# Two transformer blocks with mixed attention, pooling, convolution and feed-forward layers

A Trainium2 kernel in Tile, and a series of changes to it. Each change is traced through the code, then its result is given.

The activations of 1024 tokens by 1024 features stay in SBUF as the high and low parts `AH` and `AL`, and `mm3` builds a product from three matmuls in a one-bank PSUM tile. Weights stream by DMA through `wraw` (two buffers per tag) and are split into `wh` and `wl` in `wsp` (four buffers per tag). In the second block the loop over `seq` issues `qk2`, `tr2` and `pv2` one iteration apart, while the generators of `plan` feed projections, pooling and the output projection in between. A norm gathers squares in a `SumSq`, sums them over partitions by the matmuls of `colsum`, and lets `spread` put the scale in a PSUM tile `r` that VectorE reads. Tile sets the semaphores, and tags, pools and their slots order the reuse of a buffer by a later tile.

## The inputs

The reference program's inputs, by name, type and shape:

~~~text
x: float32 [1, 1024, 1024]
c: float32 [1, 1024]
ctx: float32 [1, 256, 1024]
c_ctx: float32 [1024]
ada_w: float32 [1, 1024, 6144]
ada_b: float32 [1, 6144]
norm1_g: float32 [1, 1024]
norm2_g: float32 [1, 1024]
w_in: float32 [1, 1024, 2304]
w_fourier: float32 [1, 256, 256]
conv_dw_w: float32 [1, 31, 256]
conv_dw_b: float32 [1, 256]
conv_norm_g: float32 [1, 256]
conv_norm_b: float32 [1, 256]
conv_pw_w: float32 [1, 256, 256]
conv_pw_b: float32 [1, 256]
na_rpb: float32 [1, 8, 15, 31]
w_out: float32 [1, 1024, 1024]
mlp_w1: float32 [1, 1024, 4096]
mlp_w2: float32 [1, 4096, 1024]
final_norm_g: float32 [1024]
c_2: float32 [1, 1024]
positions_2: int32 [1, 1024]
w_ada_2: float32 [1, 1024, 6144]
b_ada_2: float32 [1, 6144]
g_pre_mix_2: float32 [1, 1024]
g_post_mix_2: float32 [1, 1024]
g_pre_ffn_2: float32 [1, 1024]
g_post_ffn_2: float32 [1, 1024]
w_in_2: float32 [1, 1024, 2560]
w_pool_2: float32 [1, 4, 64, 64]
b_pool_2: float32 [1, 4, 64]
pool_scale_2: float32 [1, 256]
w_out_2: float32 [1, 512, 1024]
w_up_2: float32 [1, 1024, 5632]
conv_w_2: float32 [1, 3, 2816]
conv_b_2: float32 [1, 2816]
w_down_2: float32 [1, 2816, 1024]
~~~

## The kernel

This version passes the check below. Parts that the changes do not touch are left out, as marked.

~~~python
from contextlib import ExitStack
import numpy as np
import concourse.bass as bass
import concourse.tile as tile
from concourse import mybir
F32 = mybir.dt.float32
F32R = mybir.dt.float32r
I32 = mybir.dt.int32
AF = mybir.ActivationFunctionType
ALU = mybir.AluOpType
AX = mybir.AxisListType
PSUM = bass.MemoryType.PSUM
DRAM = bass.MemoryType.DRAM
P = 128
S = 1024
D = 1024
KT = 8
H = 512
NCTX = 256
RPB_PAD = 256
RPB_HEAD = 1088
VECS = [
# ... lines 23 to 27 left out
VOFF = {}
# ... lines 29 to 32 left out
NV = _o
NC = 776
def _cols(a):
    a = np.asarray(a)
    return np.ascontiguousarray(a.reshape(-1, P).T)
def _tw(w):
    k, m = w.shape
    return np.ascontiguousarray(
        w.reshape(k // P, P, m // P, P).transpose(2, 1, 0, 3).reshape(m // P, P, k)
    )
def _nw(w, cols):
    k, m = w.shape
    a = w.reshape(k // 256, 2, P, m // cols, cols).transpose(3, 0, 2, 1, 4)
    return np.ascontiguousarray(a.reshape(m // cols, k // 256, P, 2 * cols))
def _kw(w, kc, mc):
    k, m = w.shape
    a = w.reshape(k // (kc * P), kc, P, m // mc, mc).transpose(0, 3, 2, 1, 4)
    return np.ascontiguousarray(a.reshape(k // (kc * P), m // mc, P, kc * mc))
def shape_constants():
# ... lines 52 to 85 left out
    cst = np.concatenate([np.eye(P), blk[0], blk[1], m2a, m2b, np.tile(invf, (P, 1))], axis=1)
# ... lines 87 to 138 left out
def body(tc, A, stop=99, dbg=None):
    with ExitStack() as es:
        _body(tc, tc.nc, A, es, stop, dbg or {})
def _body(tc, nc, A, es, stop, dbg):
    def pool(name, bufs=1, space=None, side=None, st=None):
        kw = {}
        if space is not None:
            kw["space"] = space
        if side is not None:
            kw["side"] = side
        if space is not DRAM:
            kw["reuse_waits"] = "tile"
        return (st or es).enter_context(tc.tile_pool(name=name, bufs=bufs, **kw))
    E = {}
    def mmt():
        return E["mm"].tile([P, H], F32, tag="mm", name="mm")
    def auxt():
        return E["aux"].tile([P, H], F32, tag=E["auxtag"], name="aux")
    def banks(st, n_mm, n_aux):
        E["mm"] = pool("psmm", bufs=n_mm, space=PSUM, st=st)
        E["aux"] = pool("psaux", bufs=n_aux, space=PSUM, st=st) if n_aux else E["mm"]
        E["auxtag"] = "aux" if n_aux else "mm"
# ... lines 161 to 166 left out
    def f(t):
        return t.bitcast(F32)
    def flat(t):
        n = len(t.shape) - 1
        names = " ".join("abcde"[:n])
        return t.rearrange(f"p {names} -> p ({names})") if n > 1 else t
# ... lines 173 to 177 left out
    vec = const.tile([P, NV], F32, name="vec")
    dma(vec, A["vec"])
    def V(name):
        o, w = VOFF[name]
        return vec[:, o:o + w]
    AH = acts.tile([P, KT, S], F32R, name="AH")
    AL = acts.tile([P, KT, S], F32R, name="AL")
    def atile(k, h):
        return AH[:, k, h * H:(h + 1) * H], AL[:, k, h * H:(h + 1) * H]
    def half(h, ks=range(KT)):
        return [atile(k, h) for k in ks]
    cst = const.tile([P, NC], F32, name="cst")
    ident = cst[:, 0:P]
    ones = const.tile([P, P], F32, name="ones")
    dve.memset(ones, 1.0)
    ones_c = const.tile([P, P], F32, name="ones_c")
# ... lines 194 to 196 left out
    col_d = const.tile([P, 1], F32, name="col_d")
    dve.memset(col_d, 1.0 / D)
    mod = const.tile([P, 48], F32, name="mod")
    modc = const.tile([P, 16], F32, name="modc")
    mod2 = const.tile([P, 48], F32, name="mod2")
    cs = const.tile([P, 3, KT], F32, name="cs")
    for j, n in enumerate(("c", "c_ctx", "c_2")):
        act(cs[:, j], V(n), AF.Silu)
    def split(h, l, r, lo=None):
        pl.tensor_scalar(out=h, in0=r, scalar1=1.0, scalar2=0.0, op0=ALU.mult, op1=ALU.add)
        (lo or E["lo"]).tensor_tensor(out=l, in0=r, in1=f(h), op=ALU.subtract)
    E["lo"] = pl
    class Weights:
        def __init__(self, st, bufs_raw=3, bufs=4):
            self.raw = pool("wraw", bufs=bufs_raw, st=st)
            self.sp = pool("wsp", bufs=bufs, st=st)
        def load(self, src, width=1024, lo=None):
            r = self.raw.tile([P, width], F32, tag="wr", name="wr")
            dma(r, src)
            h = self.sp.tile([P, width], F32R, tag="wh", name="wh")
            l = self.sp.tile([P, width], F32R, tag="wl", name="wl")
            split(h, l, r, lo)
            return h, l
    W = Weights(es, 2, 4)
    def mm3(ps, wh, wl, xh, xl, start, stop_):
        mm(ps, wh, xh, start=start, stop=False)
        mm(ps, wh, xl, start=False, stop=False)
        E["last"] = mm(ps, wl, xh, start=False, stop=stop_)
    def mods_acc(src, g, v, wpool, apool=None):
        accs = [(apool or stg).tile([P, H], F32, tag=z, name="macc", bufs=2) for z in ("kh", "kl")]
        for kp in range(4):
            w = wpool.tile([P, 2, 512], F32, tag="wr", name="aw")
            dma(flat(w), src[g, kp])
            for j in range(2):
# ... lines 231 to 233 left out
                else:
                    dve.scalar_tensor_tensor(out=accs[j], in0=w[:, j], scalar=s, in1=accs[j],
                                             op0=ALU.mult, op1=ALU.add)
        pl.tensor_tensor(out=accs[0], in0=accs[0], in1=accs[1], op=ALU.add)
        return accs[0]
    def mods_red(acc, g, dst, bias):
        ps = auxt()
        for b in range(4):
            mm(ps[:, b:b + 1], acc[:, b * P:(b + 1) * P], one_col, start=True, stop=True)
        dve.tensor_tensor(out=dst[:, 4 * g:4 * g + 4], in0=ps[:, 0:4], in1=bias[:, 4 * g:4 * g + 4], op=ALU.add)
    def mods(src, g, v, dst, bias, wpool):
        mods_red(mods_acc(src, g, v, wpool), g, dst, bias)
    def mods_pair(src, g, v, wpool, apool, tags=("kh", "kl"), one=False, bufs=2):
        accs = [apool.tile([P, H], F32, tag=z, name="macc", bufs=bufs) for z in tags]
        for kp in range(4):
            w = wpool.tile([P, 2, 512], F32, tag="wr", name="aw")
            dma(flat(w), src[g, kp])
            for j in range(2):
                s = cs[:, v, 2 * kp + j:2 * kp + j + 1]
                a_ = accs[j % len(accs)]
                if kp == 0 and j < len(accs):
                    act(a_, w[:, j], AF.Copy, scale=s)
                elif j == 0 and not one:
                    dve.scalar_tensor_tensor(out=a_, in0=w[:, j], scalar=s, in1=a_, op0=ALU.mult, op1=ALU.add)
                else:
                    act(w[:, j], w[:, j], AF.Copy, scale=s)
                    pl.tensor_tensor(out=a_, in0=a_, in1=w[:, j], op=ALU.add)
            yield accs[0]
        if len(accs) == 2:
            dve.tensor_tensor(out=accs[0], in0=accs[0], in1=accs[1], op=ALU.add)
    def rstd_core(v, nb, ln=False):
        q = tmp.tile([P, 2, 4], F32, tag="rq", name="rq")
        y, t = q[:, 0, :nb], q[:, 1, :nb]
        if ln:
            act(t, v, AF.Ln)
            act(y, t, AF.Exp, scale=-0.5)
        else:
            act(t, v, AF.Sqrt)
            dve.reciprocal(out=y, in_=t)
        dve.scalar_tensor_tensor(out=t, in0=v, scalar=-0.5, in1=y, op0=ALU.mult, op1=ALU.mult)
        dve.tensor_tensor(out=t, in0=t, in1=y, op=ALU.mult)
        dve.scalar_tensor_tensor(out=y, in0=t, scalar=1.5, in1=y, op0=ALU.add, op1=ALU.mult)
        return y
    def spread(y, nb, w):
        dg = tmp.tile([P, H], F32, tag="t2", name="dg", bufs=3)
        for b in range(nb):
            dve.tensor_scalar(out=dg[:, b * P:(b + 1) * P], in0=ident, scalar1=y[:, b:b + 1], scalar2=None,
                              op0=ALU.mult)
        pr = auxt()[:, :w]
        i_ = mm(pr, ones, dg[:, :w], start=True, stop=True)
        return pr, i_
    def colsum(accs, col, w, eps):
        nb = w // P
        ps = auxt()
        for b in range(nb):
            for j, a_ in enumerate(accs):
                i_ = mm(ps[:, b:b + 1], a_[:, b * P:(b + 1) * P], col, start=(j == 0), stop=(j == len(accs) - 1))
        v = tmp.tile([P, 4], F32, tag="rv", name="rv")[:, :nb]
        dve.tensor_scalar(out=v, in0=ps[:, 0:nb], scalar1=eps, scalar2=None, op0=ALU.add)
        return v, nb, i_
    def rstd_of(accs, col, eps, w=H, ln=False):
        v, nb, _ = colsum(accs, col, w, eps)
        return spread(rstd_core(v, nb, ln), nb, w)[0]
    class SumSq:
        def __init__(self, w=H, tag="nacc", pool_=None, engs=(0,)):
            self.accs, self.kept = {}, []
            self.pool, self.tag = pool_ or tmp, tag
            self.n = 0
            self.w = w
            self.engs = engs
        def add(self, x, scale=None, keep=False):
            kw = {} if scale is None else {"scale": scale}
            e = self.engs[self.n % len(self.engs)]
            self.n += 1
            if e not in self.accs:
                self.accs[e] = self.pool.tile([P, H], F32, tag=f"{self.tag}{e}", name="acc")[:, :self.w]
                act(self.accs[e], x, AF.Square, **kw)
                return
            sq = tmp.tile([P, H], F32, tag="t2", name="nsq", bufs=3)[:, :self.w]
            act(sq, x, AF.Square, **kw)
            if keep:
                self.kept.append(sq)
            else:
                (dve, pl)[e].tensor_tensor(out=self.accs[e], in0=self.accs[e], in1=sq, op=ALU.add)
        def all(self):
            return list(self.accs.values()) + self.kept
    def modnorm(x, r, a, sh, hi, lo, w=H, alt=False):
        u = tmp.tile([P, H], F32, tag="t2", name="nu", bufs=3)[:, :w]
        dve.scalar_tensor_tensor(out=u, in0=x, scalar=a, in1=r, op0=ALU.mult, op1=ALU.mult)
        act(hi, u, AF.Identity, bias=sh)
        if alt:
            act(u, u, AF.Identity, bias=sh)
            pl.tensor_tensor(out=lo, in0=u, in1=f(hi), op=ALU.subtract)
        else:
            dve.scalar_tensor_tensor(out=lo, in0=u, scalar=sh, in1=f(hi), op0=ALU.add, op1=ALU.subtract)
    def scales(dst, m_, o, g):
        for k in range(KT):
            dve.scalar_tensor_tensor(out=dst[:, k:k + 1], in0=m_[:, o + k:o + k + 1], scalar=1.0,
                                     in1=g[:, k:k + 1], op0=ALU.add, op1=ALU.mult)
    def dbg_act(name, ks=range(KT), fix=None):
        if name in dbg:
            for h in range(2):
                for k in ks:
                    hi, lo = atile(k, h)
                    t = tmp.tile([P, H], F32, name="dt", tag="t2", bufs=3)
                    if fix and fix(k):
                        a_, b_ = fix(k)
                        dve.tensor_tensor(out=t.rearrange(*b_[0], **b_[1]), in0=f(hi).rearrange(*a_[0], **a_[1]),
                                          in1=f(lo).rearrange(*a_[0], **a_[1]), op=ALU.add)
                    else:
                        dve.tensor_tensor(out=t, in0=f(hi), in1=f(lo), op=ALU.add)
                    dma(dbg[name][k * P:(k + 1) * P, h * H:(h + 1) * H], t)
    KH = dram.tile([4, P, S], F32, name="KH")
    KL = dram.tile([4, P, S], F32, name="KL")
    QD = dram.tile([4, 2, 2, 64, S], F32, name="QD")
    KCH = dram.tile([4, P, NCTX], F32, name="KCH")
    KCL = dram.tile([4, P, NCTX], F32, name="KCL")
    VW = dram.tile([4, 4, P, 512], F32, name="VW")
    VC = dram.tile([2, P, 512], F32, name="VC")
    MH = dram.tile([8, P, S], F32, name="MH")
    ML = dram.tile([8, P, S], F32, name="ML")
    CSD = dram.tile([2, P, S], F32, name="CSD")
    UE = dram.tile([P, 2, 2, H], F32, name="UE")
    XS = dram.tile([KT, P, S], F32, name="XS")
    a1 = const.tile([P, 2, KT], F32, name="a1")
    def proj_t(wh, wl, xt, nk=KT, n=H):
        p_ = mmt()[:, :n]
        for k in range(nk):
            mm3(p_, wh[:, k * P:(k + 1) * P], wl[:, k * P:(k + 1) * P], xt[k][0], xt[k][1],
                k == 0, k == nk - 1)
        return p_
    def hilo():
        return (stg.tile([P, H], F32R, tag="kh", name="kh"), stg.tile([P, H], F32R, tag="kl", name="kl"))
    cos = const.tile([P, KT, 8], F32, name="cos")
    sin = const.tile([P, KT, 8], F32, name="sin")
    def rope_tables(rp):
        pi_ = rp.tile([P, KT], I32, name="posi")
        dma(pi_, A["pos"])
        pf = rp.tile([P, KT], F32, name="posf")
        dve.tensor_copy(out=pf, in_=pi_)
        invf = cst[:, 768:776]
        a_ = rp.tile([P, KT, 8], F32, name="ang")
# ... lines 376 to 383 left out
        k_ = rp.tile([P, KT, 8], F32, name="rk")
        ki = rp.tile([P, KT, 8], I32, name="rki")
        kr = rp.tile([P, KT, 8], F32R, name="rkr")
        kl = rp.tile([P, KT, 8], F32, name="rkl")
# ... lines 388 to 405 left out
    with ExitStack() as sa:
# ... lines 407 to 410 left out
        vp = cv.tile([P, 2, S + 30], F32, name="vp")
        dve.memset(vp[:, :, 0:15], 0.0)
        dve.memset(vp[:, :, S + 15:S + 30], 0.0)
        vc = cv.tile([P, 2, S], F32, name="vc")
        dw = V("conv_dw_w")
        def gate(ct, h, pg, pa):
            sg = stg.tile([P, H], F32, tag="kh", name="sg")
            act(sg, pg, AF.Sigmoid)
            dve.tensor_tensor(out=vp[:, ct, 15 + h * H:15 + (h + 1) * H], in0=pa, in1=sg, op=ALU.mult)
# ... lines 420 to 426 left out
        def ctx_red(gs):
            with tc.issue_after(E["last"].ins):
                for g in gs:
                    mods_red(cacc[g], g, modc, V("ada_b"))
        cm = ctx_mods()
        def scale1(v, m_, ks):
            k0, k1 = ks[0], ks[-1] + 1
            dve.scalar_tensor_tensor(out=a1[:, v, k0:k1], in0=m_[:, 8 + k0:8 + k1], scalar=1.0,
                                     in1=V("norm1_g")[:, k0:k1], op0=ALU.add, op1=ALU.mult)
        with ExitStack() as sx:
            xa = pool("xa", side="right", st=sx)
            aw = E["aw"] = pool("aw", bufs=5, side="right", st=sx)
            def norm1(h):
                xs = xa.tile([P, KT, H], F32, name=f"xs{h}")
# ... lines 441 to 447 left out
                return xs, ss
            def apply1(h, xs, r, ks):
                for k in ks:
                    modnorm(xs[:, k], r, a1[:, 0, k:k + 1], mod[:, k:k + 1], *atile(k, h), alt=h == 0 and k % 2)
# ... lines 452 to 483 left out
        hch = hcp.tile([P, KT, NCTX], F32R, name="hch")
        hcl = hcp.tile([P, KT, NCTX], F32R, name="hcl")
# ... lines 486 to 488 left out
        def q_proj(pr, ps=None):
            wq = W.load(A["w_in_t"][6 + pr])
            for h in range(2):
                p_ = ps.tile([P, H], F32, tag="fill", name="fill") if ps else mmt()
# ... lines 493 to 506 left out
        def u_proj(j):
            wu = W.load(A["w_in_t"][j])
            p0 = proj_t(*wu, half(0))
            u0 = tmp.tile([P, H], F32, tag="t2", name="u0", bufs=3)
# ... lines 511 to 513 left out
            for e in range(2):
                us = tmp.tile([P, H], F32, tag="t2", name="us", bufs=3)
# ... lines 516 to 528 left out
        wf = stg.tile([P, 2, 256], F32, tag="kh", name="wf")
# ... lines 530 to 539 left out
        def v_tile(t):
# ... lines 541 to 550 left out
            vs = stg.tile([P, H], F32, tag="kl", name="vs")
# ... lines 552 to 585 left out
        with tc.issue_after(last_v.ins):
            with ExitStack() as sx:
                cx = pool("cxp", side="right", st=sx).tile([P, KT, NCTX], F32, name="cx")
# ... lines 589 to 604 left out
        def conv_tail():
            pwr = stg.tile([P, 2, 256], F32, tag="kh", name="pwr")
            dma(pwr, A["conv_pw"].rearrange("m p k -> p m k"))
            pwh = po_.tile([P, 2, 256], F32R, name="pwh")
            pwl = po_.tile([P, 2, 256], F32R, name="pwl")
# ... lines 610 to 660 left out
        btile = b2a.tile([P, 6, 640], F32, name="btile")
        rowm = b2a.tile([P, 2, 12], F32, name="rowm")
        colm = b2a.tile([P, 3, 32], F32, name="colm")
# ... lines 664 to 675 left out
        def load_head(hd, b2):
            pr, e = divmod(hd, 2)
            rows = slice(64 * e, 64 * e + 64)
            qs = b2.tile([P, 8, P], F32R, tag=f"qs{hd % 2}", name="qs", bufs=1)
            ks = b2.tile([P, 16, 64], F32R, tag=f"ks{hd % 2}", name="ks", bufs=1)
            kl = b2.tile([64, 16, 64], F32R, tag=f"kl{hd % 2}", name="kl", bufs=1)
            vw = b2.tile([P, 4, 4, 64], F32, tag=f"vw{hd % 2}", name="vw", bufs=1)
# ... lines 683 to 687 left out
            kcs = b2.tile([P, NCTX], F32R, tag=f"kcs{hd % 2}", name="kcs", bufs=1)
            kcl = b2.tile([64, NCTX], F32R, tag=f"kcl{hd % 2}", name="kcl", bufs=1)
            vx = b2.tile([P, 2, 64], F32, tag=f"vx{hd % 2}", name="vx", bufs=1)
# ... lines 691 to 711 left out
        with sb:
            psm = pool("ps_b", space=PSUM, st=sb)
            b2 = pool("b2", bufs=2, st=sb)
            obank = psm.tile([P, H], F32, name="obank", bufs=1)
# ... lines 716 to 718 left out
            def qk(n):
# ... lines 720 to 724 left out
                s_ = psm.tile([P, 1024], F32, tag="s", name="s", bufs=3)
# ... lines 726 to 730 left out
                if n % 4 == 0:
                    den[n // 4] = b2.tile([P, 2, 4], F32, tag="den", name="den", bufs=3)
                d_ = den[n // 4][:, 0, n % 4:n % 4 + 1]
                st_ = b2.tile([P, 1], F32, tag="st", name="st", bufs=4)
                p_ = b2.tile([P, 640], F32, tag="pr", name="pr", bufs=3)
# ... lines 736 to 739 left out
            def tr(n):
                s_, p_, vw, vx = live[n]
                tp = s_[:, 256:896].rearrange("p (a b) -> p a b", a=5)
                pt = b2.tile([P, 5, P], F32, tag="pt", name="pt")
# ... lines 744 to 777 left out
            def ftile():
                return fbank.tile([P, H], F32, tag="fill", name="fill")
# ... lines 780 to 816 left out
            def fillers():
                for pr in (2, 3):
                    for _ in q_proj(pr, fbank):
                        yield 0.64
                yield from fourier()
            fill = fillers()
            need = 0.0
            on = b2.tile([P, 8, P], F32, name="on", bufs=1)
# ... lines 825 to 846 left out
    def mview(k, z):
        if k < 4:
            return z
        return z.rearrange("p (c b i) -> p b c i", c=4, b=8)
    if "mix" in dbg:
        for h in range(2):
            for k in range(KT):
                hi, lo = atile(k, h)
                t = tmp.tile([P, H], F32, name="dt", tag="t2", bufs=3)
                dve.tensor_tensor(out=t, in0=f(hi), in1=f(lo), op=ALU.add)
                d_ = dbg["mix"][k * P:(k + 1) * P, h * H:(h + 1) * H]
                t2 = tmp.tile([P, H], F32, name="dt", tag="t2", bufs=3)
# ... lines 859 to 865 left out
    def group(wt_pairs, acts_, nk, n=H):
        p_ = mmt()[:, :n]
        for i, (wh, wl) in enumerate(wt_pairs):
            mm3(p_, wh, wl, acts_[i][0], acts_[i][1], i == 0, i == nk - 1)
        return p_
    def tcols(w, k, m0=0):
        return [(w[0][:, i * P + m0:i * P + m0 + P], w[1][:, i * P + m0:i * P + m0 + P]) for i in range(k)]
    R1 = const.tile([P, 2, 4], F32, name="R1")
    a2 = const.tile([P, 2, KT], F32, name="a2")
# ... lines 875 to 877 left out
    XT = [xp.tile([P, 4, H], F32, tag=f"b{i}", name="XT") for i in range(4)]
    def X(h, k):
        return XT[2 * h + k // 4][:, k % 4]
# ... lines 881 to 883 left out
    with ExitStack() as sb:
        banks(sb, 6, 2)
        ct_ = pool("ctmp", st=sb)
        hh = pool("hh", bufs=9, st=sb)
        def norm2(h, ss):
            r = rstd_of(ss.all(), col_d, 1.0e-6)
            for k in range(KT):
                modnorm(X(h, k), r, a2[:, 0, k:k + 1], mod[:, 24 + k:25 + k], *atile(k, h))
# ... lines 892 to 916 left out
        def up1(ms):
            ws = [W.load(A["w1"][m]) for m in ms]
            for h in range(2):
                for m, w in zip(ms, ws):
                    p_ = group(tcols(w, KT), half(h), KT)
                    r = tmp.tile([P, H], F32, tag="t2", name="r", bufs=3)
                    act(r, p_, AF.Relu)
                    s = ct_.tile([P, H], F32, tag="hs", name="hs")
                    pl.tensor_tensor(out=s, in0=r, in1=r, op=ALU.mult)
                    a_ = hh.tile([P, H], F32R, tag="hh", name="hh")
                    b_ = hh.tile([P, H], F32R, tag="hl", name="hl")
# ... lines 928 to 942 left out
        def down_m(c, mp, w, h):
            for j in range(2):
                m = 2 * mp + j
                p_ = group([(w[0][:, k * 256 + j * P:k * 256 + (j + 1) * P],
                             w[1][:, k * 256 + j * P:k * 256 + (j + 1) * P]) for k in range(4)],
                           [hid[4 * c + k, h] for k in range(4)], 4)
                dve.scalar_tensor_tensor(out=X(h, m), in0=p_, scalar=mod[:, 40 + m:41 + m],
                                         in1=X(h, m), op0=ALU.mult, op1=ALU.add)
                if c == 7:
                    fsum[h][0].add(X(h, m))
                    fsum[h][1].add(X(h, m), scale=V("final_norm_g")[:, m:m + 1])
        fsum = [[SumSq(), SumSq(tag=f"nacc2{h}", pool_=ct_, engs=(1,))] for h in range(2)]
        def finish1(h):
            v1, nb, _ = colsum(fsum[h][0].all(), col_d, H, 1.0e-6)
            v2, _, _ = colsum(fsum[h][1].all(), col_d, H, 0.0)
            y1 = R1[:, h]
            dve.tensor_copy(out=y1, in_=rstd_core(v1, nb))
            t = tmp.tile([P, 4], F32, tag="rt", name="rt")
            dve.tensor_tensor(out=t, in0=v2, in1=y1, op=ALU.mult)
# ... lines 962 to 967 left out
            r1s[h] = stg.tile([P, H], F32, tag="kh", name="r1s")
# ... lines 969 to 998 left out
    OG = dram.tile([2, S, 264], F32, name="OG")
    a3 = const.tile([P, 3, KT], F32, name="a3")
    with ExitStack() as sd:
        qkv = pool("qkv", st=sd)
        d2 = pool("d2", bufs=2, st=sd)
        ps_ = sd.enter_context(ExitStack())
        banks(ps_, 3, 0)
        psd = pool("psd", bufs=3, space=PSUM, st=ps_)
        T = {}
        buf = {1: 0, 2: 1, 0: 0}
        place = {"v0": (xp, "b0"), "q1": (xp, "b1"), "k1": (xp, "b2"), "v1": (xp, "b3"),
                 "q0": (qkv, "q0"), "k0": (qkv, "k0")}
        def big(nm, shape, name):
            return place[nm][0].tile(shape, F32, tag=place[nm][1], name=name)
# ... lines 1013 to 1019 left out
        def keys(g, t):
            if g == 0 and t > 0:
                return slice((t - 1) * P, (t + 1) * P), 2
            if g == 1 and t > 3:
                return slice(t - 4, t - 4 + 4 * 255 + 1, 4), 2
            return tok(g, t), 1
# ... lines 1026 to 1037 left out
        def proj2(g, seq):
            wq = {}
            for n_, (w_, t) in enumerate(seq):
                if w_ not in wq:
                    wq[w_] = [W.load(A["w_qkv2"][kc, 3 * g + w_]) for kc in range(2)]
                    if len(wq) > 2:
                        wq.pop(next(iter(wq)))
                    nm = "qkv"[w_]
                    if (g, nm) not in T:
                        T[g, nm] = big(nm + str(buf[g]), [P, 2, S] if w_ < 2 else [P, KT, 256], nm + "T")
                p_ = mmt()[:, :256]
                for k in range(KT):
                    sl = tok(g, t) if w_ == 2 else slice(t * P, (t + 1) * P)
                    xh, xl = AH[:, k, sl], AL[:, k, sl]
                    wh, wl = (z[:, (k % 4) * 256:(k % 4 + 1) * 256] for z in wq[w_][k // 4])
                    mm(p_, xh, wh, start=(k == 0), stop=False)
                    mm(p_, xh, wl, start=False, stop=False)
                    mm(p_, xl, wh, start=False, stop=(k == KT - 1))
                if len(pend) > 1 or (pend and w_ == 2):
                    trans()
                if w_ == 2:
                    act(T[g, "v"][:, t], p_, AF.Copy)
                else:
                    nat = d2.tile([P, 4, 64], F32, tag="nat", name="nat", bufs=4)
                    act(flat(nat), p_, AF.Copy, scale=-0.125 if w_ == 0 else 1.0)
                    rt = d2.tile([P, 4, 4, 8], F32, tag="rt", name="rt")
                    cb = cos[:, t:t + 1, :].to_broadcast([P, 4, 8])
                    sb_ = sin[:, t:t + 1, :].to_broadcast([P, 4, 8])
                    t1, t2 = nat[:, :, 0:8], nat[:, :, 8:16]
                    pl.tensor_tensor(out=rt[:, 0], in0=t1, in1=cb, op=ALU.mult)
                    pl.tensor_tensor(out=rt[:, 1], in0=t2, in1=sb_, op=ALU.mult)
                    pl.tensor_tensor(out=rt[:, 2], in0=t2, in1=cb, op=ALU.mult)
                    pl.tensor_tensor(out=rt[:, 3], in0=t1, in1=sb_, op=ALU.mult)
                    pl.tensor_tensor(out=t1, in0=rt[:, 0], in1=rt[:, 1], op=ALU.subtract)
                    pl.tensor_tensor(out=t2, in0=rt[:, 2], in1=rt[:, 3], op=ALU.add)
                    pend.append((g, w_, t, nat))
                if n_ == len(seq) - 1:
                    while pend:
                        trans()
                yield
# ... lines 1078 to 1080 left out
        def qk2(n):
            g, t, j = n
            if j == 0:
                outs[g, t] = d2.tile([P, 4, 66], F32, tag="ot", name="ot", bufs=4)
            ot = outs[g, t]
            rows = slice(64 * (j % 2), 64 * (j % 2) + 64)
            ksl, nk = keys(g, t)
            w = nk * P
            s_ = psd.tile([P, 2, 256], F32, tag="s", name="s")
            mm(s_[:, 0, :w], T[g, "q"][rows, j // 2, tok(g, t)], T[g, "k"][rows, j // 2, ksl], start=True, stop=True)
            mask = cst[:, 640:768] if g == 2 else cst[:, 640 - w:640]
            p_ = d2.tile([P, 256], F32, tag="p", name="p", bufs=3)[:, :w]
            dve.tensor_tensor_reduce(out=p_, in0=s_[:, 0, :w], in1=mask, scale=1.0, scalar=3.0e38,
                                     op0=ALU.add, op1=ALU.min, accum_out=ot[:, j, 65:66])
            act(p_, p_, AF.Exp, bias=ot[:, j, 65:66], scale=-1.0, accum_out=ot[:, j, 64:65])
            live[n] = (s_, p_, nk)
        def tr2(n):
            g, t, j = n
            s_, p_, nk = live[n]
            w = nk * P
            pt = d2.tile([P, 2, P], F32, tag="pt", name="pt")
            for i in range(nk):
                nc.tensor.transpose(s_[:, 1, i * P:(i + 1) * P], p_[:, i * P:(i + 1) * P], ident)
            if j % 2:
                act(flat(pt)[:, :w], s_[:, 1, :w], AF.Copy)
            else:
                dve.tensor_copy(out=flat(pt)[:, :w], in_=s_[:, 1, :w])
            live[n] = (pt, nk)
        obs = {}
        def pv2(n):
            g, t, j = n
            pt, nk = live.pop(n)
            if j == 0:
                if g == 0:
                    og = []
                    for i in (1, 2):
                        z = d2.tile([P, 4, 66], F32, tag=f"og{i}", name="og")
                        dma(flat(z), OG[i - 1, t * P:(t + 1) * P, :])
                        og.append(z)
                    outs["m", t] = og
                obs[g, t] = psd.tile([P, 4, 64], F32, tag="o", name="o", bufs=2)
            o_ = obs[g, t]
            for i in range(nk):
                vt = t if i == nk - 1 else (t - 1 if g == 0 else t - 4)
                mm(o_[:, j], pt[:, i], T[g, "v"][:, vt, 64 * j:64 * j + 64], start=(i == 0), stop=(i == nk - 1))
            if j == 3:
                obs.pop((g, t))
                ot = outs.pop((g, t))
                act(ot[:, :, 0:64], o_, AF.Copy)
                if g > 0:
                    sl = tok(g, t)
                    st_ = sl.step or 1
                    dma(bass.AP(tensor=OG.tensor, offset=OG.offset + ((g - 1) * S + sl.start) * 264,
                                ap=[[st_ * 264, P], [1, 264]]), ot.rearrange("p a b -> p (a b)"))
                else:
                    merge(t, ot)
        def merge(t, ot):
            og = [ot] + outs.pop(("m", t))
            e_ = dve if t % 4 == 3 else pl
            q = d2.tile([P, 6, 4], F32, tag="mg", name="mg")
            M = q[:, 0:1]
# ... lines 1142 to 1148 left out
            s_ = d2.tile([P, 3, 4], F32, tag="mg2", name="mg2")
# ... lines 1150 to 1154 left out
            acc = d2.tile([P, 4, 64], F32, tag="macc2", name="macc2", bufs=3)
            for g in range(3):
# ... lines 1157 to 1160 left out
                if g:
                    e_.tensor_tensor(out=acc, in0=acc, in1=z, op=ALU.add)
            accs[t] = acc
        def merge_out(t):
            acc = accs.pop(t)
            tp = mmt()
            for j in range(2):
                nc.tensor.transpose(tp[:, j * P:(j + 1) * P], flat(acc)[:, j * P:(j + 1) * P], ident)
            src = tp[:, 0:256].rearrange("p (a b) -> p a b", a=2)
            act(AH[:, 2:4, t * P:(t + 1) * P], src, AF.Copy)
            dve.tensor_tensor(out=AL[:, 2:4, t * P:(t + 1) * P], in0=src, in1=f(AH[:, 2:4, t * P:(t + 1) * P]),
                              op=ALU.subtract)
        PB = {}
        def pool_u():
            u = PB["u"] = big("q1", [P, 2, S], "up")
            for ct in range(2):
                w = W.load(A["w_u2"][ct])
                for h in range(2):
                    p_ = group(tcols(w, KT), half(h), KT)
                    act(u[:, ct, h * H:(h + 1) * H], p_, AF.Copy)
                    yield
        def pool_mix():
            u = PB["u"]
            bc = PB["bc"] = big("k1", [P, 2, 2, S // 2], "bc").rearrange("p a b c -> p a (b c)")
            rc = d2.tile([P, 2, 16], F32, tag="rc", name="rc", bufs=1)
            dma(flat(rc), A["rcnt"])
            def dbl(dst, src, w, rows):
                pl.tensor_tensor(out=dst[rows, w:S], in0=src[rows, w:S], in1=src[rows, 0:S - w], op=ALU.add)
                act(dst[rows, 0:w], src[rows, 0:w], AF.Copy)
            full, top = slice(0, P), slice(64, P)
            B, C = bc[:, 0], bc[:, 1]
# ... lines 1192 to 1204 left out
        def pool_out():
            u = PB["u"]
            wp = d2.tile([P, 256], F32, tag="wp", name="wp", bufs=1)
            dma(wp, A["w_pool"])
            bs = d2.tile([P, 2], F32, tag="bs", name="bs", bufs=1)
            dve.tensor_tensor(out=bs, in0=V("b_pool_2"), in1=V("pool_scale_2"), op=ALU.mult)
            for h in range(2):
                for ct in range(2):
                    p_ = mmt()
                    mm(p_, wp[:, ct * P:(ct + 1) * P], u[:, ct, h * H:(h + 1) * H], start=True, stop=True)
                    y = tmp.tile([P, H], F32, tag="t2", name="yp", bufs=3)
                    act(y, p_, AF.Identity, scale=V("pool_scale_2")[:, ct:ct + 1], bias=bs[:, ct:ct + 1])
                    hi, lo = atile(ct, h)
                    split(hi, lo, y)
                    yield
        Y = {}
        ssq = {}
        def sub(h, w0, w, ks=range(KT)):
            return [[z[:, w0:w0 + w] for z in atile(k, h)] for k in ks]
        def w_out2(h, w0=0, w=H):
            if h == 0:
                PB["w"] = [W.load(A["w_out2"][0, mp]) for mp in range(4)]
            ws = PB["w"]
            if w0 == 0:
                Y[h] = [big(tg, [P, 4, H], "Y2") for tg in (("v1", "k1"), ("q1", "v0"))[h]]
            ss = ssq[h, w0] = SumSq(w, engs=(0, 1))
            for m in range(KT):
                wt = ws[m // 2]
                o_ = (m % 2) * P
                p_ = group([(wt[0][:, k * 256 + o_:k * 256 + o_ + P], wt[1][:, k * 256 + o_:k * 256 + o_ + P])
                            for k in range(4)], sub(h, w0, w, range(4)), 4, n=w)
                y = Y[h][m // 4][:, m % 4, w0:w0 + w]
                act(y, p_, AF.Copy)
                ss.add(y)
                yield
        def post(h, w0=0, w=H):
            sl = slice(h * H + w0, h * H + w0 + w)
            xst = [stg.tile([P, H], F32, tag=tg, name="xst")[:, :w] for tg in ("kh", "kl") for _ in range(2)]
            for k in range(4):
                dma(xst[k], XS[k, :, sl])
            r = rstd_of(ssq[h, w0].all(), col_d, 1.0e-6, w, ln=h == 0)
            yield
            s2 = SumSq(w, engs=(0, 1))
            ys = [Y[h][k // 4][:, k % 4, w0:w0 + w] for k in range(KT)]
            for k in range(KT):
                y = ys[k]
                dve.scalar_tensor_tensor(out=y, in0=y, scalar=a3[:, 1, k:k + 1], in1=r, op0=ALU.mult, op1=ALU.mult)
                (dve if k % 2 else pl).tensor_tensor(out=y, in0=y, in1=xst[k % 4], op=ALU.add)
                if k < 4:
                    dma(xst[k], XS[k + 4, :, sl])
                s2.add(y)
                dma_st(XS[k, :, sl], y)
                yield
            r = rstd_of(s2.all(), col_d, 1.0e-6, w)
            at = sub(h, w0, w)
            yield
            for k in range(KT):
                modnorm(ys[k], r, a3[:, 0, k:k + 1], mod2[:, 24 + k:25 + k], *at[k], w=w, alt=k % 2)
                yield
        def run(it):
            for _ in it:
                pass
        def chain(*its):
            for it in its:
                yield from it
        lo4, hi4 = range(4), range(4, 8)
        h0 = [(w_, t) for w_ in range(3) for t in lo4]
        h1 = [(w_, t) for w_ in (2, 1, 0) for t in hi4]
        run(proj2(1, h0))
        finish_x(1)
        def merges(ts):
            for t in ts:
                merge_out(t)
            yield
        def mix_now():
            pool_mix()
            yield
        seq = [(g, t, j) for g in (1, 2, 0) for t in range(KT) for j in range(4)]
        full = [(w_, t) for w_ in range(3) for t in range(KT)]
        scales(a3[:, 0], mod2, 32, V("g_pre_ffn_2"))
        dve.tensor_tensor(out=a3[:, 1], in0=mod2[:, 16:24], in1=V("g_post_mix_2"), op=ALU.mult)
        dve.tensor_tensor(out=a3[:, 2], in0=mod2[:, 40:48], in1=V("g_post_ffn_2"), op=ALU.mult)
        p0 = post(0)
        plan = [
            (0, 16, 12, proj2(1, h1)),
            (16, 32, 24, proj2(2, full)),
            (32, 64, 12, proj2(0, h0)),
            (64, 80, 17, chain(pool_u(), mix_now(), proj2(0, h1))),
            (82, 92, 13, chain(pool_out(), merges(lo4), w_out2(0))),
        ]
        w2a = w_out2(1, 0, 256)
        for i in range(len(seq) + 2):
            if i < len(seq):
                qk2(seq[i])
            if 0 <= i - 1 < len(seq):
                tr2(seq[i - 1])
            for a_, b_, n_, it in plan:
                if a_ <= i < b_:
                    for _ in range((i - a_ + 1) * n_ // (b_ - a_) - (i - a_) * n_ // (b_ - a_)):
                        next(it, None)
                    if i == b_ - 1:
                        run(it)
            if i == 91:
                run(merges((4, 5)))
            if i >= 98:
                next(w2a, None)
            if i >= 2:
                pv2(seq[i - 2])
            if i >= 97:
                next(p0, None)
        for _ in w2a:
            next(p0, None)
        run(merges((6, 7)))
        for nm, ks in (("pool", (0, 1)), ("attn2", (2, 3))):
            if nm in dbg:
                for h in range(2):
                    for i, k in enumerate(ks):
                        hi, lo = atile(k, h)
                        t = tmp.tile([P, H], F32, name="dt", tag="t2", bufs=3)
                        dve.tensor_tensor(out=t, in0=f(hi), in1=f(lo), op=ALU.add)
                        dma(dbg[nm][i * P:(i + 1) * P, h * H:(h + 1) * H], t)
        if stop <= 7:
            return
        ps_.close()
        banks(sd, 6, 2)
        for _ in w_out2(1, 256, 256):
            for _ in range(2):
                next(p0, None)
        run(p0)
        pa, pb = (post(1, w0, 256) for w0 in (0, 256))
        for _ in range(5):
            next(pa, None)
        for _ in pb:
            next(pa, None)
    sx.close()
    dbg_act("h3")
    if stop <= 8:
        return
    with ExitStack() as sf:
        banks(sf, 6, 2)
        yp = pool("yp", st=sf)
        Y = yp.tile([P, 2, KT, H], F32, name="Y3")
        gp = pool("gp", bufs=2, st=sf)
        hp = pool("hp", bufs=6, st=sf)
        cw = V("conv_w_2")
        cb = V("conv_b_2")
        hid = {}
        Gs = {}
        def w_up(j):
            return W.load(A["w_up"][j]), W.load(A["w_up"][22 + j])
        def up_half(j, h, w):
            wg, wv = w
            if h == 0:
                Gs[j] = gp.tile([P, 2 + S], F32, tag="G", name="G", bufs=3)
                pl.memset(Gs[j][:, 0:2], 0.0)
            G = Gs[j]
            p_ = group(tcols(wg, KT), half(h), KT)
            act(G[:, 2 + h * H:2 + (h + 1) * H], p_, AF.Copy)
            C = gp.tile([P, H], F32, tag="C", name="C", bufs=2)
            act(C, p_, AF.Identity, scale=cw[:, 44 + j:45 + j], bias=cb[:, j:j + 1])
            for i in range(2):
                dve.scalar_tensor_tensor(out=C, in0=G[:, h * H + i:h * H + i + H],
                                         scalar=cw[:, 22 * i + j:22 * i + j + 1],
                                         in1=C, op0=ALU.mult, op1=ALU.add)
            act(C, C, AF.Gelu_apprx_tanh)
            p_ = group(tcols(wv, KT), half(h), KT)
            dve.tensor_tensor(out=C, in0=p_, in1=C, op=ALU.mult)
            a_ = hp.tile([P, H], F32R, tag="hh", name="hh")
            b_ = hp.tile([P, H], F32R, tag="hl", name="hl")
            act(a_, C, AF.Copy)
            dve.tensor_tensor(out=b_, in0=C, in1=f(a_), op=ALU.subtract)
            hid[j, h] = (a_, b_)
        def up2(j):
            w = w_up(j)
            for h in range(2):
                up_half(j, h, w)
        parts = [(0, 0, H), (1, 0, 256), (1, 256, 256)]
        sums = {z: SumSq(z[2], engs=(0, 1)) for z in parts}
        def down_m(cs_, ws, m, h, w0=0, n=H):
            o_ = (m % 4) * P
            y = Y[:, h, m, w0:w0 + n]
            p_ = group([(w[0][:, k * 512 + o_:k * 512 + o_ + P], w[1][:, k * 512 + o_:k * 512 + o_ + P])
                        for w in ws for k in range(2)],
                       [[z[:, w0:w0 + n] for z in hid[2 * c + k, h]] for c in cs_ for k in range(2)],
                       2 * len(cs_), n=n)
            if cs_[0] == 0:
                act(y, p_, AF.Copy)
            else:
                dve.tensor_tensor(out=y, in0=p_, in1=y, op=ALU.add)
            if cs_[-1] == 10:
                sums[h, w0, n].add(y, keep=w0 > 0 and m > 5)
        def rstd_y(h, w0, n):
            if "y2" in dbg:
                for k in range(KT):
                    dma(dbg["y2"][k * P:(k + 1) * P, h * H + w0:h * H + w0 + n], Y[:, h, k, w0:w0 + n])
            return rstd_of(sums[h, w0, n].all(), col_d, 1.0e-6, n)
        def finish(r, h, w0, n):
            for k in range(KT):
                y = Y[:, h, k, w0:w0 + n]
                sl = slice(h * H + w0, h * H + w0 + n)
                dve.scalar_tensor_tensor(out=y, in0=y, scalar=a3[:, 2, k:k + 1], in1=r, op0=ALU.mult, op1=ALU.mult)
                (pl if k % 3 == 0 else dve).tensor_tensor(out=y, in0=y, in1=f(AH[:, k, sl]), op=ALU.add)
                dma(A["out"][k, :, sl], y)
        def down2(c):
            ws = [W.load(A["w_down"][c, q]) for q in range(2)]
            for q in range(2):
                for h in range(2 if c < 9 else 1):
                    for m in range(4):
                        down_m((c,), (ws[q],), 4 * q + m, h)
            return ws
        def last_down(w9):
            for k in range(0, KT, 2):
                dma(f(AH[:, k:k + 2]), XS[k:k + 2].rearrange("a p b -> p a b"))
            w10 = [W.load(A["w_down"][10, q]) for q in range(2)]
            for m in range(KT):
                down_m((10,), (w10[m // 4],), m, 0)
            for i in (1, 2):
                h, w0, n = parts[i]
                for m in range(KT):
                    if m == 4:
                        r = rstd_y(*parts[i - 1])
                    down_m((9, 10), (w9[m // 4], w10[m // 4]), m, h, w0, n)
                finish(r, *parts[i - 1])
            finish(rstd_y(*parts[2]), *parts[2])
        ws = [w_up(j) for j in range(2)]
        for j in range(2):
            up_half(j, 0, ws[j])
        ws.append(w_up(2))
        up_half(2, 0, ws[2])
        up_half(2, 1, ws[2])
# ... lines 1435 to 1442 left out
OUT = (KT, P, S)
def finish(o):
    return np.ascontiguousarray(np.asarray(o).reshape(D, S).T)[None]
def kernel(**inputs):
    import concourse.bacc as _bacc
    from concourse.bass_utils import run_bass_kernel_spmd as _run
    nc = _bacc.Bacc("TRN2", target_bir_lowering=False, num_devices=1)
    arrays, A = {}, {}
    for name, a in prepare(inputs).items():
        arrays[f"in_{name}_dram"] = a
        A[name] = nc.dram_tensor(f"in_{name}_dram", a.shape, mybir.dt.from_np(a.dtype), kind="ExternalInput").ap()
    A["out"] = nc.dram_tensor("out_0_dram", OUT, F32, kind="ExternalOutput").ap()
    with tile.TileContext(nc) as tc:
        body(tc, A)
    r = _run(nc, [arrays], core_ids=[0])
    return finish(r.results[0]["out_0_dram"])
~~~

## The check

Each version is built for the chip and then run in the instruction-level simulator with its race detector on. The run must end, and the outputs must be finite and agree with the reference within bounds. A version can fail by a data race (a PSUM bank conflict among them), a semaphore race, a deadlock, NaN or inf, wrong values, a read of memory that it has not written, or a refusal by the build. The simulator fills memory that was never written with NaN and refuses most reads of bytes that still belong to an earlier tile. Tile gives a tile its slot at its first write; tiles of one tag take their slots in the order in which the code first writes them, while other ready work may be reordered; a deadlock over slots is found when the kernel is built.

## Change 1, to the kernel above

~~~diff
--- before.py
+++ after.py
@@ -1379,7 +1379,7 @@
             for h in range(2):
                 up_half(j, h, w)
         parts = [(0, 0, H), (1, 0, 256), (1, 256, 256)]
-        sums = {z: SumSq(z[2], engs=(0, 1)) for z in parts}
+        sums = {z: SumSq(z[2], engs=(0, 1) if z[0] else (1,)) for z in parts}
         def down_m(cs_, ws, m, h, w0=0, n=H):
             o_ = (m % 4) * P
             y = Y[:, h, m, w0:w0 + n]
@@ -1398,8 +1398,8 @@
                 for k in range(KT):
                     dma(dbg["y2"][k * P:(k + 1) * P, h * H + w0:h * H + w0 + n], Y[:, h, k, w0:w0 + n])
             return rstd_of(sums[h, w0, n].all(), col_d, 1.0e-6, n)
-        def finish(r, h, w0, n):
-            for k in range(KT):
+        def finish(r, h, w0, n, ks=range(KT), pm=3):
+            for k in ks:
                 y = Y[:, h, k, w0:w0 + n]
                 sl = slice(h * H + w0, h * H + w0 + n)
                 dve.scalar_tensor_tensor(out=y, in0=y, scalar=a3[:, 2, k:k + 1], in1=r, op0=ALU.mult, op1=ALU.mult)
~~~

The change lets the first entry of `parts` in `sums` accumulate its squares through the GpSimd accumulator alone, and gives `finish` the parameters `ks` and `pm`, of which only `ks` is used. Two things are to be checked: whether the `nacc1` tiles of the three parts each get a slot before their first write, and whether `colsum` over a single accumulator still sums all eight squares.

`sums[0, 0, 512]` has `engs` of one member, so `e` is always 1 and the part opens a `nacc1` tile and no `nacc0`. The other parts keep `(0, 1)`, so `nacc1` is first written three times, in the order of `parts`. The accumulators of `post` are read before that: `run(p0)` and `for _ in pb` run their generators out, and `pa` gets 5 + 18 calls for 18 steps. In `last_down` a part's squares for m = 0 to 3 precede the `rstd_y` of the part before it. If they wait for a slot, the only `t2` tiles they hold are those of m = 2 and 3, and the `colsum` matmuls that free the slot need no `t2` tile, just finished squares and an `aux` bank. No circle forms.

The first `add` writes its Square into the tile and the next seven go through `nsq` and `(dve, pl)[1]`; `keep` is false at `w0` 0. In `colsum`, `len(accs)` is 1, so each column's single matmul carries both `start` and `stop`. All eight squares are summed, and `finish` by default visits all eight `k`.

Verdict: it passes the check.

Result: the version passed the check.

## Change 2, on top of change 1

This one passes the check and is taken as given; some later changes start from it.

~~~diff
--- before.py
+++ after.py
@@ -1222,7 +1222,7 @@
         def sub(h, w0, w, ks=range(KT)):
             return [[z[:, w0:w0 + w] for z in atile(k, h)] for k in ks]
         def w_out2(h, w0=0, w=H):
-            if h == 0:
+            if (h, w0) == (0, 0):
                 PB["w"] = [W.load(A["w_out2"][0, mp]) for mp in range(4)]
             ws = PB["w"]
             if w0 == 0:
@@ -1403,7 +1403,7 @@
                 y = Y[:, h, k, w0:w0 + n]
                 sl = slice(h * H + w0, h * H + w0 + n)
                 dve.scalar_tensor_tensor(out=y, in0=y, scalar=a3[:, 2, k:k + 1], in1=r, op0=ALU.mult, op1=ALU.mult)
-                (pl if k % 3 == 0 else dve).tensor_tensor(out=y, in0=y, in1=f(AH[:, k, sl]), op=ALU.add)
+                (pl if k % pm == 0 else dve).tensor_tensor(out=y, in0=y, in1=f(AH[:, k, sl]), op=ALU.add)
                 dma(A["out"][k, :, sl], y)
         def down2(c):
             ws = [W.load(A["w_down"][c, q]) for q in range(2)]
~~~

## Change 3, on top of change 2

~~~diff
--- before.py
+++ after.py
@@ -1,3 +1,4 @@
+W1, W2, WD, PN, PCN, PD, LN = 86,94,1,1,1,5,True
 from contextlib import ExitStack
 import numpy as np
 import concourse.bass as bass
@@ -1242,7 +1243,7 @@
             xst = [stg.tile([P, H], F32, tag=tg, name="xst")[:, :w] for tg in ("kh", "kl") for _ in range(2)]
             for k in range(4):
                 dma(xst[k], XS[k, :, sl])
-            r = rstd_of(ssq[h, w0].all(), col_d, 1.0e-6, w, ln=h == 0)
+            r = rstd_of(ssq[h, w0].all(), col_d, 1.0e-6, w, ln=LN and h == 0)
             yield
             s2 = SumSq(w, engs=(0, 1))
             ys = [Y[h][k // 4][:, k % 4, w0:w0 + w] for k in range(KT)]
@@ -1255,7 +1256,7 @@
                 s2.add(y)
                 dma_st(XS[k, :, sl], y)
                 yield
-            r = rstd_of(s2.all(), col_d, 1.0e-6, w)
+            r = rstd_of(s2.all(), col_d, 1.0e-6, w, ln=LN and h == 0)
             at = sub(h, w0, w)
             yield
             for k in range(KT):
@@ -1284,15 +1285,19 @@
         scales(a3[:, 0], mod2, 32, V("g_pre_ffn_2"))
         dve.tensor_tensor(out=a3[:, 1], in0=mod2[:, 16:24], in1=V("g_post_mix_2"), op=ALU.mult)
         dve.tensor_tensor(out=a3[:, 2], in0=mod2[:, 40:48], in1=V("g_post_ffn_2"), op=ALU.mult)
-        p0 = post(0)
+        pa, pb, pc, pd = (post(h, w0, 256) for h in range(2) for w0 in (0, 256))
+        wa, wb, wc, wd = (w_out2(h, w0, 256) for h in range(2) for w0 in (0, 256))
+        def steps(it, n):
+            for _ in range(n):
+                next(it, None)
         plan = [
             (0, 16, 12, proj2(1, h1)),
             (16, 32, 24, proj2(2, full)),
             (32, 64, 12, proj2(0, h0)),
-            (64, 80, 17, chain(pool_u(), mix_now(), proj2(0, h1))),
-            (82, 92, 13, chain(pool_out(), merges(lo4), w_out2(0))),
+            (64, 78, 17, chain(pool_u(), mix_now(), proj2(0, h1))),
+            (78, W1, 13, chain(pool_out(), merges((0, 1)), wa)),
+            (W1, W2, 9, chain(merges((2, 3)), wb)),
         ]
-        w2a = w_out2(1, 0, 256)
         for i in range(len(seq) + 2):
             if i < len(seq):
                 qk2(seq[i])
@@ -1300,20 +1305,22 @@
                 tr2(seq[i - 1])
             for a_, b_, n_, it in plan:
                 if a_ <= i < b_:
-                    for _ in range((i - a_ + 1) * n_ // (b_ - a_) - (i - a_) * n_ // (b_ - a_)):
-                        next(it, None)
+                    steps(it, (i - a_ + 1) * n_ // (b_ - a_) - (i - a_) * n_ // (b_ - a_))
                     if i == b_ - 1:
                         run(it)
-            if i == 91:
+            if i == W2:
                 run(merges((4, 5)))
-            if i >= 98:
-                next(w2a, None)
+            if i > W2:
+                steps(wc, 1)
             if i >= 2:
                 pv2(seq[i - 2])
-            if i >= 97:
-                next(p0, None)
-        for _ in w2a:
-            next(p0, None)
+            if i > W1 + WD:
+                steps(pa, PN)
+            if i > W2 + WD:
+                steps(pb, 1)
+        for _ in wc:
+            steps(pa, 2)
+            steps(pb, 2)
         run(merges((6, 7)))
         for nm, ks in (("pool", (0, 1)), ("attn2", (2, 3))):
             if nm in dbg:
@@ -1327,15 +1334,16 @@
             return
         ps_.close()
         banks(sd, 6, 2)
-        for _ in w_out2(1, 256, 256):
-            for _ in range(2):
-                next(p0, None)
-        run(p0)
-        pa, pb = (post(1, w0, 256) for w0 in (0, 256))
-        for _ in range(5):
-            next(pa, None)
-        for _ in pb:
-            next(pa, None)
+        for _ in wd:
+            steps(pa, 2)
+            steps(pb, 2)
+            steps(pc, PCN)
+        run(pa)
+        run(pb)
+        steps(pc, PD)
+        for _ in pd:
+            steps(pc, 1)
+        run(pc)
     sx.close()
     dbg_act("h3")
     if stop <= 8:
@@ -1418,14 +1426,19 @@
             w10 = [W.load(A["w_down"][10, q]) for q in range(2)]
             for m in range(KT):
                 down_m((10,), (w10[m // 4],), m, 0)
+            r = None
             for i in (1, 2):
                 h, w0, n = parts[i]
                 for m in range(KT):
                     if m == 4:
                         r = rstd_y(*parts[i - 1])
                     down_m((9, 10), (w9[m // 4], w10[m // 4]), m, h, w0, n)
-                finish(r, *parts[i - 1])
-            finish(rstd_y(*parts[2]), *parts[2])
+                if i == 1:
+                    finish(r, *parts[0], pm=1)
+            finish(r, *parts[1], range(4), 1)
+            r2 = rstd_y(*parts[2])
+            finish(r, *parts[1], range(4, KT), 1)
+            finish(r2, *parts[2], range(KT), 2)
         ws = [w_up(j) for j in range(2)]
         for j in range(2):
             up_half(j, 0, ws[j])
~~~

The change splits the output projection and `post` into four 256-column generators each, reschedules them around the attention loop, and reorders the last `finish` calls. Two things are to be checked: whether every PSUM tile `r` that `pa` or `pb` still reads keeps its bank past `ps_.close()`, and whether the `nacc0` and `nacc1` slots held by `ssq` and `s2` are released before later accumulators need them.

`banks(ps_, 3, 0)` keeps every `r` in three banks that `ps_.close()` gives back, and `banks(sd, 6, 2)` claims all eight that the Trainium skill, "PSUM — Partial Sum Buffer", lists. `pa` is done by then. `pb` has made 2 + 10 of its 18 steps, so its second `r` is still read by `modnorm` for k = 2 to 7, two per step of `wd`; k = 6 and 7 stand behind m = 2.

Both `psmm` pools open on an empty PSUM, so the old three banks are the first three of the new six. A `p_` laid over `r` waits for k = 7. `t2` tiles are first written in code order, so `nu` of k = 6 waits for `nsq` of m = 2, whose `y` likely comes from the blocked `p_` or one behind it. The circle is closed.

When `wd` starts, only `ssq[1, 0]` is unread among the earlier accumulators, and its `colsum` needs nothing of `wd`. The stalled matmuls keep the four `wh` slots of `PB["w"]`, so the loads of `w_up` never get one.

Verdict: it deadlocks.

Result: the version deadlocked.

~~~text
DeadlockException: Deadlock detected!
Tile wh_15354 (needed by I-15356, InstTensorScalarPtr from kernel.py::207) is waiting for a slot of tag 'wh' (without tag= or offset=, a tile's tag is its name) of pool 'wsp' (bufs=4); all of that tag's slots are held by wh_13904, wh_13910, wh_13916, wh_13922.
Tile wr_15364 (needed by I-15365, InstDMACopy from kernel.py::216) is waiting for a slot of tag 'wr' (without tag= or offset=, a tile's tag is its name) of pool 'wraw' (bufs=2); all of that tag's slots are held by wr_15352, wr_15358.
Tile G_15924 (needed by I-15925, InstMemset from kernel.py::1367) is waiting for a slot of tag 'G' (without tag= or offset=, a tile's tag is its name) of pool 'gp' (bufs=3); all of that tag's slots are held by G_15376, G_15439, G_15514.
[cut]
~~~

## Change 4, on top of change 1

~~~diff
--- before.py
+++ after.py
@@ -1,3 +1,4 @@
+W1, W2, WD, PN, PCN, PD, LN, SE, SB = 86,94,1,1,1,5,False,(1,),3
 from contextlib import ExitStack
 import numpy as np
 import concourse.bass as bass
@@ -295,18 +296,21 @@
         v, nb, _ = colsum(accs, col, w, eps)
         return spread(rstd_core(v, nb, ln), nb, w)[0]
     class SumSq:
-        def __init__(self, w=H, tag="nacc", pool_=None, engs=(0,)):
+        def __init__(self, w=H, tag="nacc", pool_=None, engs=(0,), bufs=None):
             self.accs, self.kept = {}, []
             self.pool, self.tag = pool_ or tmp, tag
             self.n = 0
             self.w = w
+            self.bufs = bufs
             self.engs = engs
         def add(self, x, scale=None, keep=False):
             kw = {} if scale is None else {"scale": scale}
             e = self.engs[self.n % len(self.engs)]
             self.n += 1
             if e not in self.accs:
-                self.accs[e] = self.pool.tile([P, H], F32, tag=f"{self.tag}{e}", name="acc")[:, :self.w]
+                kb = {} if self.bufs is None else {"bufs": self.bufs}
+                self.accs[e] = self.pool.tile([P, self.w if kb else H], F32, tag=f"{self.tag}{e}", name="acc",
+                                              **kb)[:, :self.w]
                 act(self.accs[e], x, AF.Square, **kw)
                 return
             sq = tmp.tile([P, H], F32, tag="t2", name="nsq", bufs=3)[:, :self.w]
@@ -1002,7 +1006,7 @@
         qkv = pool("qkv", st=sd)
         d2 = pool("d2", bufs=2, st=sd)
         ps_ = sd.enter_context(ExitStack())
-        banks(ps_, 3, 0)
+        banks(sd, 3, 0)
         psd = pool("psd", bufs=3, space=PSUM, st=ps_)
         T = {}
         buf = {1: 0, 2: 1, 0: 0}
@@ -1222,15 +1226,17 @@
         def sub(h, w0, w, ks=range(KT)):
             return [[z[:, w0:w0 + w] for z in atile(k, h)] for k in ks]
         def w_out2(h, w0=0, w=H):
-            if h == 0:
+            if (h, w0) == (0, 0):
                 PB["w"] = [W.load(A["w_out2"][0, mp]) for mp in range(4)]
             ws = PB["w"]
             if w0 == 0:
-                Y[h] = [big(tg, [P, 4, H], "Y2") for tg in (("v1", "k1"), ("q1", "v0"))[h]]
-            ss = ssq[h, w0] = SumSq(w, engs=(0, 1))
+                Y[h] = []
+            ss = ssq[h, w0] = SumSq(w, "ya", d2, SE, SB)
             for m in range(KT):
                 wt = ws[m // 2]
                 o_ = (m % 2) * P
+                if w0 == 0 and m % 4 == 0:
+                    Y[h].append(big((("v1", "k1"), ("q1", "v0"))[h][m // 4], [P, 4, H], "Y2"))
                 p_ = group([(wt[0][:, k * 256 + o_:k * 256 + o_ + P], wt[1][:, k * 256 + o_:k * 256 + o_ + P])
                             for k in range(4)], sub(h, w0, w, range(4)), 4, n=w)
                 y = Y[h][m // 4][:, m % 4, w0:w0 + w]
@@ -1239,10 +1245,11 @@
                 yield
         def post(h, w0=0, w=H):
             sl = slice(h * H + w0, h * H + w0 + w)
-            xst = [stg.tile([P, H], F32, tag=tg, name="xst")[:, :w] for tg in ("kh", "kl") for _ in range(2)]
+            xt = [stg.tile([P, H], F32, tag=("kh", "kl")[w0 > 0], name="xst") for _ in range(2)]
+            xst = [z[:, o_:o_ + w] for z in xt for o_ in (0, w)]
             for k in range(4):
                 dma(xst[k], XS[k, :, sl])
-            r = rstd_of(ssq[h, w0].all(), col_d, 1.0e-6, w, ln=h == 0)
+            r = rstd_of(ssq[h, w0].all(), col_d, 1.0e-6, w, ln=LN and h == 0)
             yield
             s2 = SumSq(w, engs=(0, 1))
             ys = [Y[h][k // 4][:, k % 4, w0:w0 + w] for k in range(KT)]
@@ -1255,7 +1262,7 @@
                 s2.add(y)
                 dma_st(XS[k, :, sl], y)
                 yield
-            r = rstd_of(s2.all(), col_d, 1.0e-6, w)
+            r = rstd_of(s2.all(), col_d, 1.0e-6, w, ln=LN and h == 0)
             at = sub(h, w0, w)
             yield
             for k in range(KT):
@@ -1284,15 +1291,19 @@
         scales(a3[:, 0], mod2, 32, V("g_pre_ffn_2"))
         dve.tensor_tensor(out=a3[:, 1], in0=mod2[:, 16:24], in1=V("g_post_mix_2"), op=ALU.mult)
         dve.tensor_tensor(out=a3[:, 2], in0=mod2[:, 40:48], in1=V("g_post_ffn_2"), op=ALU.mult)
-        p0 = post(0)
+        pa, pb, pc, pd = (post(h, w0, 256) for h in range(2) for w0 in (0, 256))
+        wa, wb, wc, wd = (w_out2(h, w0, 256) for h in range(2) for w0 in (0, 256))
+        def steps(it, n):
+            for _ in range(n):
+                next(it, None)
         plan = [
             (0, 16, 12, proj2(1, h1)),
             (16, 32, 24, proj2(2, full)),
             (32, 64, 12, proj2(0, h0)),
-            (64, 80, 17, chain(pool_u(), mix_now(), proj2(0, h1))),
-            (82, 92, 13, chain(pool_out(), merges(lo4), w_out2(0))),
+            (64, 78, 17, chain(pool_u(), mix_now(), proj2(0, h1))),
+            (78, W1, 13, chain(pool_out(), merges((0, 1)), wa)),
+            (W1, W2, 9, chain(merges((2, 3)), wb)),
         ]
-        w2a = w_out2(1, 0, 256)
         for i in range(len(seq) + 2):
             if i < len(seq):
                 qk2(seq[i])
@@ -1300,20 +1311,22 @@
                 tr2(seq[i - 1])
             for a_, b_, n_, it in plan:
                 if a_ <= i < b_:
-                    for _ in range((i - a_ + 1) * n_ // (b_ - a_) - (i - a_) * n_ // (b_ - a_)):
-                        next(it, None)
+                    steps(it, (i - a_ + 1) * n_ // (b_ - a_) - (i - a_) * n_ // (b_ - a_))
                     if i == b_ - 1:
                         run(it)
-            if i == 91:
+            if i == W2:
                 run(merges((4, 5)))
-            if i >= 98:
-                next(w2a, None)
+            if i > W2:
+                steps(wc, 1)
             if i >= 2:
                 pv2(seq[i - 2])
-            if i >= 97:
-                next(p0, None)
-        for _ in w2a:
-            next(p0, None)
+            if i > W1 + WD:
+                steps(pa, PN)
+            if i > W2 + WD:
+                steps(pb, 1)
+        for _ in wc:
+            steps(pa, 2)
+            steps(pb, 2)
         run(merges((6, 7)))
         for nm, ks in (("pool", (0, 1)), ("attn2", (2, 3))):
             if nm in dbg:
@@ -1326,16 +1339,17 @@
         if stop <= 7:
             return
         ps_.close()
-        banks(sd, 6, 2)
-        for _ in w_out2(1, 256, 256):
-            for _ in range(2):
-                next(p0, None)
-        run(p0)
-        pa, pb = (post(1, w0, 256) for w0 in (0, 256))
-        for _ in range(5):
-            next(pa, None)
-        for _ in pb:
-            next(pa, None)
+        E["mm"] = pool("psm5", bufs=5, space=PSUM, st=sd)
+        for _ in wd:
+            steps(pa, 2)
+            steps(pb, 2)
+            steps(pc, PCN)
+        run(pa)
+        run(pb)
+        steps(pc, PD)
+        for _ in pd:
+            steps(pc, 1)
+        run(pc)
     sx.close()
     dbg_act("h3")
     if stop <= 8:
~~~

The change splits `w_out2` and `post` into four 256-column generators each, puts the `ssq` accumulators in `d2` under `ya1`, and opens `psmm` on `sd`. Two things are to be checked: whether `psmm` keeps each live `r` valid past `ps_.close()` and fits beside `psm5` in eight banks, and whether three `ya1` slots serve the four generators in their order of first writes.

`banks(sd, 3, 0)` gives `psmm` three banks and makes it `E["aux"]` too, so each `r` lies there. `psd` has three `s` and two `o` tiles of one bank each; 3 + 5 fills the eight banks given by the Trainium skill, "PSUM — Partial Sum Buffer". `ps_.close()` ends only `psd`, and `psm5` takes its five banks, whose last readers in `tr2` and `pv2` come earlier in the code. Only `E["mm"]` moves, so no `p_` of `wd` lies over an `r`. Before the close at most two `r` are live and at least one bank rotates. After it, `pb`'s second `r`, `pc`'s `ps` and `pc`'s first `r` make three tiles for three banks; `pc` and `pd` later need the same three.

`SE` is `(1,)`, so each `w_out2` opens one `ya1` tile, in the order `wa`, `wb`, `wc`, `wd`. The fourth needs a slot back. The `colsum` in `pa`'s first step, at i = 88, reads `wa`'s tile and depends on `wa`'s eight squares and a `psmm` bank, while `wd` starts after the loop. Three slots serve.

Verdict: it passes the check.

Result: the version passed the check.

## Change 5, on top of change 2

~~~diff
--- before.py
+++ after.py
@@ -1222,7 +1222,7 @@
         def sub(h, w0, w, ks=range(KT)):
             return [[z[:, w0:w0 + w] for z in atile(k, h)] for k in ks]
         def w_out2(h, w0=0, w=H):
-            if (h, w0) == (0, 0):
+            if h == 0:
                 PB["w"] = [W.load(A["w_out2"][0, mp]) for mp in range(4)]
             ws = PB["w"]
             if w0 == 0:
@@ -1379,7 +1379,7 @@
             for h in range(2):
                 up_half(j, h, w)
         parts = [(0, 0, H), (1, 0, 256), (1, 256, 256)]
-        sums = {z: SumSq(z[2], engs=(0, 1) if z[0] else (1,)) for z in parts}
+        sums = {z: SumSq(z[2], engs=(0, 1)) for z in parts}
         def down_m(cs_, ws, m, h, w0=0, n=H):
             o_ = (m % 4) * P
             y = Y[:, h, m, w0:w0 + n]
~~~

The change restores the `h == 0` condition for the weight load in `w_out2` and the two-engine accumulators for every entry of `sums`, keeping `ks` and `pm` in `finish`. Two things are to be checked: whether `w_out2` with `h == 0` runs only once, so that `PB["w"]` is loaded once, and whether the `nacc0` and `nacc1` tiles of all `parts` obtain slots in their write order.

`w_out2` is called as `w_out2(0)` in `plan`, as `w_out2(1, 0, 256)` for `w2a`, and as `w_out2(1, 256, 256)` after `ps_.close()`. Only the first has `h` 0, and a generator enters its body once, so four `W.load` calls bind `PB["w"]` and fill the four slots of `wh` and `wl`. Until the third call ends no other `W.load` is issued: `proj2(0, h1)` is run out at i = 79, and `pool_out` loads `wp` into `d2`. The weights stay resident.

Each part again opens `nacc0` at m = 0 and `nacc1` at m = 1, in the order of `parts`. The next part's m = 0 to 3 stand before the `rstd_y` that reads the part before. Squares waiting for an accumulator hold the `t2` tiles of m = 2 and 3, two of three. That `colsum` takes no `t2` tile; it needs finished squares and one of two `aux` banks, so it runs, frees both accumulators, and the waiting squares follow. `pm` keeps its default 3 in both `finish` calls.

Verdict: it passes the check.

Result: the version passed the check.
